# A change to a kernel

A Trainium2 kernel in raw Bass. Each change is traced through the code before it is run; then its result is given, and at the end why.

## The inputs

From the reference program:

~~~python
D_MODEL = 1024
BATCH = 1
SEQ = 512
DEPTH = 1
D_CONV = D_MODEL
CONV_WIDTH = 3
N_HEADS = 16
HEAD_DIM = 64
D_ATTN = N_HEADS * HEAD_DIM
ATTN_PATTERNS = ((128, 1), (512, 4), (2048, 16))
QB = 128
IN_COLS = 4 * D_CONV + 4 * D_ATTN + 2 * D_MODEL
EPS = 1e-6
NEG_INF = -1e30
FORCE_SCORE = 1e9
ROPE_THETA = 500000.0
Q_BLOCK = 128
A_HEADS = 8
A_KV_HEADS = 2
A_HEAD_DIM = 64
A_ROPE_DIM = A_HEAD_DIM // 4
CMP_LEN = 32
CMP_STRIDE = 16
CMP_HIDDEN = 256
SLC_LEN = 64
SLC_TOPK = 16
WINDOW = 512
A_WIDTH = A_HEADS * A_HEAD_DIM
A_KV_WIDTH = A_KV_HEADS * A_HEAD_DIM
B_HEADS = 8
Q_LORA = 256
KV_LORA = 128
B_NOPE = 64
B_ROPE = 32
B_V = 64
B_QK = B_NOPE + B_ROPE
B_WIDTH = B_HEADS * B_V
MIX_WIDTH = A_WIDTH + B_WIDTH
IN_SIZES = (A_WIDTH, A_KV_WIDTH, A_KV_WIDTH, A_KV_WIDTH, A_KV_WIDTH, A_KV_WIDTH, A_KV_WIDTH,
            3 * A_HEADS, Q_LORA, KV_LORA, B_ROPE)
IN_WIDTH = sum(IN_SIZES)
P_HEADS = 8
N_KEYS = 128
N_EXPERTS = N_KEYS * N_KEYS
P_KEY_DIM = 256
P_TOPK = 16
def setup_inputs(seed=0):
    out = dict(first_inputs(seed))
    for name, value in second_inputs(seed + 1).items():
        if name != "x":
            out[name + "_2"] = value
    return out
def setup_inputs(seed=0):
    import zlib
    import numpy as np
    out = dict(_drawn_inputs(seed))
    spreads = {}
    factors = {'norm_g': 3.433,
     'b_merge': 8.0,
     'norm1_gain_2': 3.031,
     'nsa_q_gain_2': 8.0,
     'nsa_kc_gain_2': 8.0,
     'nsa_ks_gain_2': 8.0,
     'nsa_kw_gain_2': 8.0,
     'mla_q_lora_gain_2': 5.789,
     'mla_kv_lora_gain_2': 5.125,
     'mla_q_gain_2': 6.065,
     'mla_k_gain_2': 5.643,
     'out_gain_a_2': 5.417,
     'out_gain_b_2': 5.332,
     'norm2_gain_2': 8.0,
     'peer_w_q_2': 5.375,
     'peer_sub_keys_2': 5.353,
     'peer_u_2': 5.925,
     'peer_v_2': 5.339}
    for name, (base, spread) in spreads.items():
        noise = np.random.default_rng([zlib.crc32(name.encode()), seed]).standard_normal(out[name].shape)
        drawn = base * np.exp(spread * noise) if base else spread * noise
        out[name] = __import__('jax').numpy.asarray(drawn.astype(out[name].dtype))
    for name, factor in factors.items():
        out[name] = (out[name] * factor).astype(out[name].dtype)
    return out
~~~

## The kernel

This version passes the check below. Parts that the changes do not touch are left out, as marked.

~~~python
from contextlib import ExitStack
import concourse.bass as bass
import numpy as np
from concourse import mybir
F32 = mybir.dt.float32
F32R = mybir.dt.float32r
I32 = mybir.dt.int32
U32 = mybir.dt.uint32
ALU = mybir.AluOpType
ACT = mybir.ActivationFunctionType
AX = mybir.AxisListType.X
P = 128
T = 512
TT = T // P
D = 1024
KC = D // P
EPS = 1e-6
NEG = -1e30
LOWEST = -3e38
# ... lines 20 to 26 left out
J_V = J_U + P
GROUPS = 16
GJ = 8
JOBS = J_V + GROUPS * GJ
# ... lines 31 to 34 left out
RING = 4
AHEAD = 2
LATE = 3
N_CMP = 31
CMP_LEN = 32
CMP_STRIDE = 16
QOFF = [0, 128, 384, 768]
# ... lines 42 to 47 stand in the diff
def _consts():
    parts, at = [], 0
# ... lines 50 to 62 left out
    for base in (0, 64):
# ... lines 64 to 77 left out
    for base in (0, 64):
# ... lines 79 to 93 left out
CONSTS = _consts()
# ... lines 95 to 105 left out
class Job:
    def __init__(self, m, i=0, per=RING):
        assert per % RING == 0
        self.n = i * per + m
        self.turn = i * (per // RING) + m // RING
        self.slot = m % RING
        self.parts = (m, i, per)
    def ahead(self, by=AHEAD):
        m, i, per = self.parts
        return Job(m + by, i, per)
def two_layer_kernel(nc, tiles, x_t, consts, gains, alibi, positions, cmp_w1, cmp_w2, w_uq, w_ukv,
                     sub_keys, gates_dram, acts_dram, out):
    ctx = ExitStack()
    with ctx:
        def sem(name):
# ... lines 121 to 127 stand in the diff
        raw = at("raw", 0, [P, RING, D])
        whi = at("whi", 16 * KB, [P, RING, D], F32R)
        wlo = at("wlo", 32 * KB, [P, RING, D], F32R)
        res = at("res", 48 * KB, [P, KC, T])
        act_hi = at("act_hi", 64 * KB, [P, KC, T], F32R)
        act_lo = at("act_lo", 80 * KB, [P, KC, T], F32R)
        place = 96 * KB
        con = at("con", place, [P, CONSTS.shape[1]])
        place = (place + CONSTS.shape[1] * 4 + 31) // 32 * 32
        gain = at("gain", place, [P, N_GAIN])
        place += N_GAIN * 4
        place = (place + 31) // 32 * 32
        def cols(name, n, dt=F32):
            nonlocal place
            t = at(name, place, [P, n], dt)
            place += (n * 4 + 31) // 32 * 32
            return t
        half_b = cols("half_b", 16)
# ... lines 146 to 157 stand in the diff
        prod = at("prod", place, [P, T + 2])
# ... lines 159 to 170 stand in the diff
        ya_lo = at("ya_lo", R + 48 * KB, [P, KC, T], F32R)
# ... lines 172 to 178 left out
        bias = at("bias", A0 + 26 * KB, [P, 2, T])
# ... lines 180 to 198 left out
        ksw = at("ksw", R + 44 * KB, [P, 2, T])
        vsw = at("vsw", R + 48 * KB, [P, 2, T])
        qh = at("qh", R + 52 * KB, [P, 4, T])
# ... lines 202 to 211 left out
        hid = at("hid", R + 72 * KB, [P, 4, 2 * N_CMP])
        hid_rows = at("hid_rows", R + 74 * KB, [P, 2, 256])
        vtb = at("vtb", R + 97.75 * KB, [P, 2, TT, P])
# ... lines 215 to 217 left out
        mv = at("mv", R + 10 * KB, [P, TT, T])
# ... lines 219 to 227 stand in the diff
        pq = at("pq", R + 32 * KB, [P, 16, T])
# ... lines 229 to 252 left out
        bank = [ctx.enter_context(nc.psum_tensor(f"bank{i}", [P, T], F32)) for i in range(8)]
        def k(name, rows=slice(0, P), cols=None):
            a, b = CONST[name]
            return con[rows, a:b] if cols is None else con[rows, a + cols.start:a + cols.stop]
# ... lines 257 to 259 left out
        ident, ones = k("ident"), k("ones")
# ... lines 261 to 280 left out
        stored = sem("stored")
        named = {}
        def S(name):
            if name not in named:
                named[name] = sem(name)
            return named[name]
# ... lines 287 to 290 left out
        def make_lo(dve, j):
            dve.wait_ge(hi_made, j.n + 1)
            dve.tensor_tensor(wlo[:, j.slot, :], raw[:, j.slot, :], whi[:, j.slot, :].bitcast(F32),
                              ALU.subtract).then_inc(lo_made, 1)
        def multiply(pe, j, hi, lo, before=None, chunks=range(KC)):
            if chunks[0] == 0:
                pe.wait_ge(lo_made, j.n + 1 + RING)
                pe.wait_ge(taken[j.slot], j.turn + 1)
# ... lines 299 to 310 left out
        def was_taken(eng, j):
# ... lines 312 to 386 stand in the diff
            if tt:
                pe.wait_ge(S("sel_copied"), tt)
            for n in range(3):
                last = turn(pe, bank[4][:, n * P:(n + 1) * P], sel[:, n, :, :].rearrange("p h k -> p (h k)"), ident)
# ... lines 391 to 393 left out
        def _(sp):
# ... lines 395 to 413 left out
        def _(pool):
# ... lines 415 to 485 left out
        def _(pe):
# ... lines 487 to 608 left out
            def rotate(r_, rows, w, x):
                if r_ >= 2:
                    pe.wait_ge(S("rot_used"), r_ - 1)
                pe.matmul(bank[4 + r_ % 2][rows, :], w, x, start=True, stop=True).then_inc(S("rot_made"), 1)
# ... lines 613 to 620 left out
            for kv in range(2):
                pe.wait_ge(S("hid_made"), kv + 1)
                for half in range(2):
                    last = turn(pe, bank[kv][:, 256 + 64 * half:256 + 64 * half + 2 * N_CMP],
                                        hid_rows[0:2 * N_CMP, kv, half * P:(half + 1) * P],
                                        k("ident", slice(0, 2 * N_CMP), slice(0, 2 * N_CMP)))
                last.then_inc(S("hid_turned"), 1)
# ... lines 628 to 641 stand in the diff
            row_unit(3, 6, high)
            pe.wait_ge(S("latents"), 3)
            row_unit(4, 2, low)
# ... lines 645 to 651 stand in the diff
            rotate(5, all_, k("rot64"), ksw[:, 1, :])
# ... lines 653 to 658 left out
            pe.matmul(bank[3][:, 320:320 + N_CMP], k("rot64"), kcr[:, :], start=True, stop=True).then_inc(S("kc_rot"), 1)
# ... lines 660 to 683 left out
            for p in range(20):
# ... lines 685 to 687 left out
                if 2 <= p < 10:
                    rotate(6 + p - 2, rot_rows, k("rot32", rot_rows), mq[rot_rows, p - 2, :])
                if p == 12:
                    pe.wait_ge(S("kr_scaled"), 1)
                    rotate(14, rot_rows, k("rot32", rot_rows), krg[rot_rows, :])
# ... lines 693 to 699 stand in the diff
                    pe.wait_ge(S("mk_normed"), h - 1)
# ... lines 701 to 714 stand in the diff
                    last.then_inc(sums_made, 1)
            pe.wait_ge(S("means_made"), 4)
# ... lines 717 to 727 stand in the diff
                multiply(pe, Job(J_E + m), act_hi, act_lo, chunk_normed(2 * KC), range(4, KC))
            for m in range(4, KC):
                multiply(pe, Job(J_E + m), act_hi, act_lo)
            for m, chunk in enumerate((0, 6, 7)):
                pe.wait_ge(*((S("sq_added"), 15) if m == 0 else (sq_made, 3 * KC + chunk + 1)))
# ... lines 733 to 794 left out
        def _(act):
# ... lines 796 to 818 left out
            def exps(c, e):
                act.wait_ge(negmax_made, c * 2 + e + 1)
                for qt in range(TT):
                    s = slice(QOFF[qt], QOFF[qt] + QW[qt])
                    act.activation(prob[:, e, s], prob[:, e, s], ACT.Exp, bias=negmax[:, 4 * e + qt:4 * e + qt + 1],
                                   accum_out=den[:, 4 * e + qt:4 * e + qt + 1]).then_inc(probs_exp, 1)
# ... lines 825 to 869 left out
            with act.Fori(0, 4) as i:
                def J(m):
                    return Job(J_B + m, i, 8)
                for h in range(2):
# ... lines 874 to 876 left out
                    act.activation(tg[:, 0, :], bank[0][:, :], ACT.Tanh, scale=0.5,
                                   bias=half_b[:, bass.ds(i * 2 + h, 1)]).then_inc(taken[0], 1)
# ... lines 879 to 881 left out
                    act.activation(tg[:, 1, :], bank[2][:, :], ACT.Tanh, scale=0.5,
                                   bias=half_b[:, bass.ds(i * 2 + h + 8, 1)]).then_inc(taken[2], 1)
                    act.wait_ge(merged, i * 2 + h + 1)
                    act.activation(mg_hi[:, bass.ds(i * 2 + h, 1), :], m1[:, :], ACT.Copy,
                                   scale=0.5).then_inc(mghi_made, 1)
# ... lines 887 to 898 left out
            def copy(dst, src, sm, scale=1.0):
                act.activation(dst, src, ACT.Copy, scale=scale).then_inc(sm, 1)
            def square(dst, src, sm):
                act.activation(dst, src, ACT.Square).then_inc(sm, 1)
            def rotary_tables():
# ... lines 904 to 907 left out
                for j in range(2):
                    act.wait_ge(S("rope_made"), 2 * j + 2)
                    act.activation(rope[:, 2 * j, :], angle_abs[:, j, :], ACT.Sin, scale=-1.0,
                                   bias=k("half_pi")).then_inc(S("rope_made"), 1)
            for m in range(14):
# ... lines 913 to 925 left out
                elif m == 3:
                    act.activation(krg[0:32, :], krg[0:32, :], ACT.Tanh, scale=0.5).then_inc(done, 1)
# ... lines 928 to 942 left out
            for kv in range(2):
                act.wait_ge(S("hid_turned"), kv + 1)
                copy(hid[:, 2 * kv:2 * kv + 2, :],
                     bank[kv][:, 256:384].rearrange("p (h n) -> p h n", h=2)[:, :, 0:2 * N_CMP], S("hid_copied"))
# ... lines 947 to 953 stand in the diff
# ... lines 954 to 963 left out
                else:
# ... lines 965 to 1022 stand in the diff
                copy(act_hi[:, c, :], o_a[:, c, :] if c < 4 else o_b[:, c - 4, :], hi_act)
# ... lines 1024 to 1038 left out
            def activation_of(j, turn):
                act.wait_ge(acts_stored[(j.slot - J_U) % RING], turn * 16 + 16)
# ... lines 1041 to 1111 left out
            def group(g2, slot, last=False):
# ... lines 1113 to 1119 left out
            with act.Fori(0, GROUPS // 2 - 1) as g2:
                group(g2, 0)
# ... lines 1122 to 1131 stand in the diff
            dve.sem_inc(scores_masked, 1)
# ... lines 1133 to 1140 left out
            def reciprocal_of(n, slot):
                dve.wait_ge(roots_made, n)
                dve.reciprocal(rrow[:, slot, :], rrow[:, slot, :]).then_inc(S("newton"), 1)
# ... lines 1144 to 1170 left out
            def mask_scores(c, e):
# ... lines 1172 to 1174 left out
                for qt in range(TT):
                    b, col = QBANK[qt]
                    dve.tensor_tensor_reduce(out=prob[:, e, QOFF[qt]:QOFF[qt] + QW[qt]],
# ... lines 1178 to 1180 left out
                                             accum_out=mx[:, 4 * e + qt:4 * e + qt + 1]).then_inc(scores_masked, 1)
# ... lines 1182 to 1331 left out
            for m in range(1, 14):
# ... lines 1333 to 1339 left out
                if m == 7:
                    dve.wait_ge(S("rope_made"), 6)
                    dve.wait_ge(S("shifted"), 32)
                    for kv in range(2):
                        for grp in range(2):
# ... lines 1345 to 1348 left out
                            pos = gain[:, at0:at0 + CMP_LEN // 2].unsqueeze(2).broadcast_to((P, CMP_LEN // 2, N_CMP))
# ... lines 1350 to 1355 stand in the diff
            dve.wait_ge(ssq_made, 1)
            def by_tile(t, a, b):
                return t.rearrange("p (t n) -> p t n", t=TT)[:, :, a:b]
            for a, b, width in ((0, 12, 64), (12, 13, 256), (13, 14, 128)):
                dve.tensor_scalar(by_tile(ms[:, 0:64], a, b), by_tile(bank[7][:, 0:64], a, b), 1.0 / width, EPS,
                                  ALU.mult, ALU.add).then_inc(ms_made, 1)
# ... lines 1362 to 1408 left out
                dve.tensor_scalar(diag[0:N_CMP, grp, 0:N_CMP], k("ident", slice(0, N_CMP), slice(0, N_CMP)),
                                  rstd[0:N_CMP, grp:grp + 1], None, ALU.mult).then_inc(diag_made, 1)
# ... lines 1411 to 1420 left out
            dve.tensor_tensor(kc_tmp[:, :], bank[3][:, 320:320 + N_CMP], at_ends(1), ALU.mult).then_inc(S("kc_step"), 1)
            dve.tensor_tensor(kcr[:, :], kcr[:, :], at_ends(0), ALU.mult).then_inc(S("kc_step"), 1)
            dve.wait_ge(S("kc_step"), 2)
            dve.tensor_tensor(kcr[:, :], kcr[:, :], kc_tmp[:, :], ALU.add).then_inc(S("kc_roped"), 1)
            r96 = slice(64, 96)
            for h in range(8):
                if h == 7:
                    dve.wait_ge(S("mla_sums_made"), 8)
                    dve.tensor_scalar(by_tile(ms[:, 0:64], 0, 8), by_tile(bank[6][:, 128:192], 0, 8), 1.0 / 96, EPS,
                                      ALU.mult, ALU.add).then_inc(ms_made, 1)
# ... lines 1431 to 1433 left out
            dve.tensor_scalar(krg[r96, :], krg[r96, :], g("mk", 0, r96), None, ALU.mult).then_inc(S("kr_scaled"), 1)
            dve.wait_ge(S("kr_scaled"), 1)
            apply_rope(14, krg[r96, :], r96, 1)
            dve.wait_ge(S("mla_sums_made"), 16)
# ... lines 1438 to 1471 stand in the diff
            dve.wait_ge(S("kr_spread"), 1)
            for h in range(9):
                if h < 8:
                    diag_unit(6 + h, 8 + h)
                if h:
                    dve.wait_ge(row_made, 7 + h)
# ... lines 1478 to 1530 stand in the diff
                make_act_lo(o_a[:, c, :], 2 * KC, c)
            invert(5, 1)
            split_activations(lambda kc: (o_b[:, kc - 4, :], o_b[:, kc - 4, :]), "out", 1, 2 * KC, 4, 4)
            for m in range(8):
                j = Job(J_E + m)
                result_of(dve, j)
                dve.tensor_tensor(res[:, m, :], res[:, m, :], bank[j.slot][:, :], ALU.add).then_inc(taken[j.slot], 1)
# ... lines 1538 to 1557 left out
            step = S("route_step")
# ... lines 1559 to 1704 left out
    part = {n: w_in[8 * j:8 * j + 8] for j, n in enumerate("xc bg cg zc q k v za gc ga".split())}
# ... lines 1706 to 1709 left out
    cut = np.cumsum([0, 512, 128, 128, 128, 128, 128, 128, 24, 256, 128, 32])
    q, kc, vc, ks, vs, kw, vw, gt, cq, ckv, kr = (w2[:, cut[j]:cut[j + 1]] for j in range(11))
    order = [h for c in range(4) for h in (c, c + 4)]
    qh = q.reshape(D, 8, 64)[:, order].reshape(D, 512)
# ... lines 1714 to 1772 left out
~~~

## The check

Each version is built for the chip and then run in the instruction-level simulator with its race detector on. The run must end, and the outputs must be finite and agree with the reference within bounds. A version can fail by a data race, a semaphore race, a deadlock, NaN or inf, wrong values, a read of memory that it has not written, or a refusal by the build. The simulator fills memory that was never written with NaN and refuses most reads of bytes that still belong to an earlier tile. The race detector takes semaphore waits and drains, with what follows from them, as order. Queue order serves between TensorE's matmuls and transposes, except in the row-tile case below; on another engine it does not order a compute instruction's write after an earlier compute instruction's read, whatever the distance. It also counts as data races, when nothing orders them, two engines on one PSUM bank and 32-partition quadrant, reads included; two matmuls from different row tiles of one tiling mode into one bank and quadrant; and two Pool instructions in which different Q7 cores both read or both write the same 16 partitions, the cores being counted from each operand's start partition. A wait on an engine's compute instruction covers its earlier compute instructions. Most reads of SBUF or PSUM bytes last written under another tensor's name are refused, padding included.

## Change 1, to the kernel above

~~~diff
--- before.py
+++ after.py
@@ -42,6 +42,9 @@
 QW = [128, 256, 384, 512]
 QALL = 1280
 QBANK = [(0, 0), (0, 128), (1, 0), (2, 0)]
+PAIR_STEPS = [[(0, 0), (1, 128)], [(2, 0)], [(3, 0)]]
+PAIR_AT = [(0, 384), (384, 384), (768, 512)]
+MASKED = [4, 6, 8]
 SCALE_A = 64.0 ** -0.5
 SCALE_B = 96.0 ** -0.5
 CONST = {}
@@ -121,7 +124,7 @@
             return ctx.enter_context(nc.semaphore(name))
         KB = 1024
         base = nc.sbuf_base if isinstance(nc.sbuf_base, int) else 0
-        base = (base + 63) // 64 * 64
+        base = (base + 255) // 256 * 256
         def at(name, place, shape, dt=F32):
             return nc.alloc_sbuf_tensor_at(name, shape, dt, offset=base + int(place))
         ROW = 2 * KB
@@ -146,12 +149,12 @@
         neg_half = cols("neg_half", 64)
         ms = cols("ms", 64)
         rstd = cols("rstd", 64)
-        mx = cols("mx", 24)
+        mx = cols("mx", 32)
         negmax = cols("negmax", 24)
         waited = cols("waited", 2)
-        den = cols("den", 24)
-        inv = cols("inv", 24)
-        factor = cols("factor", 24)
+        den = cols("den", 32)
+        inv = cols("inv", 32)
+        factor = cols("factor", 32)
         rq_a = cols("rq_a", 32)
         rq_b = cols("rq_b", 32)
         gate = cols("gate", TT * 24)
@@ -159,12 +162,12 @@
         m1 = at("m1", place, [P, T])
         cprob = cols("cprob", 2 * P)
         kcr = cols("kcr", N_CMP)
-        kc_sq = cols("kc_sq", N_CMP)
-        kc_tmp = cols("kc_tmp", N_CMP)
+        kc_sq = cprob[:, 0:N_CMP]
+        kc_tmp = cprob[:, 32:32 + N_CMP]
         vcs = cols("vcs", P)
         w2s = at("w2s", place, [P, 2, 2, 64])
         place += 1024
-        R = (place + 31) // 32 * 32
+        R = (place + 63) // 64 * 64
         yc_hi = at("yc_hi", R, [P, KC, T], F32R)
         yc_lo = at("yc_lo", R + 16 * KB, [P, KC, T], F32R)
         ya_hi = at("ya_hi", R + 32 * KB, [P, KC, T], F32R)
@@ -219,9 +222,11 @@
         sqb = at("sqb", R + 18 * KB, [P, 2, T])
         mq = at("mq", 64 * KB, [P, 8, T])
         mk = at("mk", 80 * KB, [P, 8, T])
-        prob3 = at("prob3", R + 18 * KB, [P, 3, QALL])
-        probT2 = at("probT2", R + 60 * KB, [P, 2, TT, T])
+        pair_prob = [[at(f"pair_prob{n}_{e}", R + a * KB, [P, QALL]) for e, a in enumerate(places)]
+                     for n, places in enumerate([(18, 23), (28, 60), (65, 70), (0, 5)])]
         cprobT = at("cprobT", R + 76 * KB, [P, T])
+        cmp_prob = cprob[:, :].rearrange("p (t e n) -> p t e n", t=TT, e=2)
+        cmp_real = cmp_prob[:, :, :, 0:N_CMP]
         o_a = at("o_a", R + 33 * KB, [P, 4, T])
         o_b = at("o_b", R + 90 * KB, [P, 4, T])
         sqo = at("sqo", R + 78 * KB, [P, 4, T])
@@ -312,75 +317,77 @@
             eng.wait_ge(taken[j.slot], j.turn + 2)
         def turn(pe, out, x, unit):
             return pe.transpose(out, x, unit)
-        PASSES = []
+        half = [slice(0, 64), slice(64, P)]
+        PAIRS = []
         for c in range(4):
-            for grp in range(2):
-                rows = slice(64 * grp, 64 * grp + 64)
-                for b in range(2):
-                    PASSES.append(dict(
-                        q=qh[rows, c, :], k=ksw[rows, b, :], v=[vtb[:, b, kb, rows] for kb in range(TT)],
-                        rows=rows, rq=(rq_a, 2 * c + grp), gate=(c + 4 * grp, 1 + b), first=(b == 0), last=False,
-                        head=2 * c + grp if b else None, chunk=c, group=grp, opens=(b == 0 and grp == 0),
-                        closes=(b == 1 and grp == 1)))
-        for h in range(8):
-            rows = slice(64 * (h % 2), 64 * (h % 2) + 64)
-            PASSES.append(dict(
-                q=mq[0:96, h, :], k=mk[0:96, h, :], v=[mv[:, kb, 64 * h:64 * h + 64] for kb in range(TT)],
-                rows=rows, rq=(rq_b, h), gate=None, first=True, last=True, head=None, chunk=4 + h // 2,
-                opens=(h % 2 == 0), closes=(h % 2 == 1)))
-        def rq_col(x, tt):
-            t, h = x["rq"]
-            return t[:, tt * 8 + h:tt * 8 + h + 1]
-        def pass_scores(pe, p):
-            x = PASSES[p]
-            if p:
-                pe.wait_ge(S("p_masked"), 4 * p)
-                heads = sum(y["head"] is not None for y in PASSES[:p])
-                if heads:
-                    pe.wait_ge(S("c_masked"), 4 * heads)
+            for b in range(2):
+                PAIRS.append(dict(
+                    q=[qh[half[e], c, :] for e in range(2)], k=[ksw[half[e], b, :] for e in range(2)],
+                    v=[[vtb[:, b, kb, half[e]] for kb in range(TT)] for e in range(2)],
+                    rq=(rq_a, 2 * c), gate=3 * c + 1 + b, first=(b == 0), last=False, cmp=c if b else None,
+                    chunk=c, closes=(b == 1)))
+        for j in range(4):
+            PAIRS.append(dict(
+                q=[mq[0:96, 2 * j + e, :] for e in range(2)], k=[mk[0:96, 2 * j + e, :] for e in range(2)],
+                v=[[mv[:, kb, 64 * (2 * j + e):64 * (2 * j + e) + 64] for kb in range(TT)] for e in range(2)],
+                rq=(rq_b, 2 * j), gate=None, first=True, last=True, cmp=None, chunk=4 + j, closes=True))
+        def score_bank(i, step, e):
+            return bank[2 * ((3 * i + step) % 2) + e]
+        def pair_col(i, e, qt):
+            return 8 * (i % 3) + 2 * qt + e
+        def pair_scores(pe, i, step):
+            x = PAIRS[i]
+            before = 3 * i + step - 2
+            if before >= 0:
+                pe.wait_ge(S("p_masked"), 8 * (before // 3) + MASKED[before % 3])
+                y = PAIRS[before // 3]
+                if y["cmp"] is not None and before % 3 == 0:
+                    pe.wait_ge(S("c_scaled_in"), 2 * y["cmp"] + 2)
+            for qt, col in PAIR_STEPS[step]:
+                for e in range(2):
+                    last = pe.matmul(score_bank(i, step, e)[:, col:col + QW[qt]], x["q"][e][:, qt * P:(qt + 1) * P],
+                                     x["k"][e][:, 0:QW[qt]], start=True, stop=True)
+            if step == 0 and x["cmp"] is not None:
+                for qt in range(TT):
+                    for e in range(2):
+                        last = pe.matmul(score_bank(i, step, e)[:, 384 + 32 * qt:384 + 32 * qt + N_CMP],
+                                         x["q"][e][:, qt * P:(qt + 1) * P], kcr[half[e], :], start=True, stop=True)
+            last.then_inc(S("p_scores"), 1)
+        def pair_turn(pe, i, e):
+            pe.wait_ge(S("p_scaled"), 8 * i + 4 * e + 4)
+            for step in range(3):
+                t = 6 * i + 3 * e + step
+                if t >= 2:
+                    pe.wait_ge(S("p_copied"), t - 1)
+                for qt, col in PAIR_STEPS[step]:
+                    for kb in range(qt + 1):
+                        last = turn(pe, bank[4 + t % 2][:, col + kb * P:col + (kb + 1) * P],
+                                    pair_prob[i % 4][e][:, QOFF[qt] + kb * P:QOFF[qt] + (kb + 1) * P], ident)
+                last.then_inc(S("p_turned"), 1)
+        def cmp_turn(pe, c):
+            pe.wait_ge(S("c_scaled"), c + 1)
+            if c:
+                pe.wait_ge(S("c_copied"), c)
             for qt in range(TT):
-                b, col = QBANK[qt]
-                pe.matmul(bank[b][:, col:col + QW[qt]], x["q"][:, qt * P:(qt + 1) * P], x["k"][:, 0:QW[qt]],
-                          start=True, stop=True).then_inc(S("p_scores"), 1)
-            if x["head"] is not None:
-                for qt in range(TT):
-                    last = pe.matmul(bank[0][:, 384 + 32 * qt:384 + 32 * qt + N_CMP],
-                                     x["q"][:, qt * P:(qt + 1) * P], kcr[x["rows"], :], start=True, stop=True)
-                last.then_inc(S("c_scores"), 1)
-        def pass_turn(pe, p):
-            x = PASSES[p]
-            pe.wait_ge(S("p_scaled"), 4 * p + 4)
-            if p:
-                pe.wait_ge(S("p_copied"), 4 * p)
+                last = turn(pe, bank[7][0:64, qt * P:(qt + 1) * P], cprob[:, 64 * qt:64 * qt + 64], ident)
+            last.then_inc(S("c_turned"), 1)
+        def pair_mix(pe, i):
+            x = PAIRS[i]
+            pe.wait_ge(S("p_copied"), 6 * i + 6)
+            if x["first"] and x["chunk"]:
+                pe.wait_ge(S("o_taken"), x["chunk"])
             for qt in range(TT):
-                b, col = QBANK[qt]
                 for kb in range(qt + 1):
-                    last = turn(pe, bank[3 + b][:, col + kb * P:col + (kb + 1) * P],
-                                        prob3[:, p % 3, QOFF[qt] + kb * P:QOFF[qt] + (kb + 1) * P], ident)
-                last.then_inc(S("p_turned"), 1)
-            if x["head"] is not None:
-                h = x["head"]
-                pe.wait_ge(S("c_scaled"), 4 * h + 4)
-                if h:
-                    pe.wait_ge(S("c_copied"), h)
-                for qt in range(TT):
-                    last = turn(pe, bank[7][0:N_CMP, qt * P:(qt + 1) * P],
-                                        cprob[:, P * (h % 2) + 32 * qt:P * (h % 2) + 32 * qt + N_CMP], ident)
-                last.then_inc(S("c_turned"), 1)
-        def pass_mix(pe, p):
-            x = PASSES[p]
-            rows = x["rows"]
-            pe.wait_ge(S("p_copied"), 4 * p + 4)
-            if x["opens"] and x["chunk"]:
-                pe.wait_ge(S("o_taken"), x["chunk"])
-            for kb in range(TT):
-                last = pe.matmul(bank[6][rows, kb * P:T], x["v"][kb], probT2[:, p % 2, kb, kb * P:T],
-                                 start=(x["first"] and kb == 0), stop=(x["last"] and kb == TT - 1))
-            if x["head"] is not None:
-                pe.wait_ge(S("c_copied"), x["head"] + 1)
-                grp = x["group"]
-                last = pe.matmul(bank[6][rows, :], vcs[0:N_CMP, 64 * grp:64 * grp + 64], cprobT[0:N_CMP, :],
-                                 start=False, stop=True)
+                    at_ = QOFF[qt] + kb * P
+                    for e in range(2):
+                        last = pe.matmul(bank[6][half[e], qt * P:(qt + 1) * P], x["v"][e][kb],
+                                         pair_prob[i % 4][e][:, at_:at_ + P],
+                                         start=(x["first"] and qt == 0), stop=(x["last"] and qt == TT - 1 and kb == qt))
+            if x["cmp"] is not None:
+                pe.wait_ge(S("c_copied"), x["cmp"] + 1)
+                for e in range(2):
+                    rows = slice(32 * e, 32 * e + N_CMP)
+                    last = pe.matmul(bank[6][half[e], :], vcs[rows, half[e]], cprobT[rows, :], start=False, stop=True)
             last.then_inc(S("p_mixed"), 1)
         def turn_selection(pe, tt):
             pe.wait_ge(S("selected"), tt + 1)
@@ -628,14 +635,14 @@
             pe.wait_ge(S("hid_copied"), 2)
             pe.wait_ge(S("w2_landed"), 16)
             for grp in range(2):
-                for half in range(2):
-                    pe.matmul(bank[3][64 * grp:64 * grp + 64, 0:N_CMP], w2s[:, 0, half, :],
-                              hid[:, half, grp * N_CMP:(grp + 1) * N_CMP], start=(half == 0), stop=(half == 1))
+                for part in range(2):
+                    pe.matmul(bank[3][64 * grp:64 * grp + 64, 0:N_CMP], w2s[:, 0, part, :],
+                              hid[:, part, grp * N_CMP:(grp + 1) * N_CMP], start=(part == 0), stop=(part == 1))
             for grp in range(2):
-                for half in range(2):
-                    last = pe.matmul(bank[3][0:N_CMP, 64 + 64 * grp:128 + 64 * grp],
-                                     hid[:, 2 + half, grp * N_CMP:(grp + 1) * N_CMP], w2s[:, 1, half, :],
-                                     start=(half == 0), stop=(half == 1))
+                for part in range(2):
+                    last = pe.matmul(bank[3][32 * grp:32 * grp + N_CMP, 64 + 64 * grp:128 + 64 * grp],
+                                     hid[:, 2 + part, grp * N_CMP:(grp + 1) * N_CMP], w2s[:, 1, part, :],
+                                     start=(part == 0), stop=(part == 1))
             last.then_inc(S("kc_made"), 1)
             pe.wait_ge(S("latents"), 2)
             row_unit(2, 6, low)
@@ -645,7 +652,7 @@
             row_unit(5, 2, high)
             for c in range(2, 4):
                 rotate(c, all_, k("rot64"), qh[:, c, :])
-            pe.wait_ge(S("kc_copied"), 3)
+            pe.wait_ge(S("kc_copied"), 4)
             pe.matmul(bank[7][0:N_CMP, 96:98], kc_sq[:, :], halves, start=True, stop=True).then_inc(ssq_made, 1)
             pe.wait_ge(S("kw_normed"), 2)
             rotate(4, all_, k("rot64"), ksw[:, 0, :])
@@ -693,7 +700,8 @@
             pe.wait_ge(S("roped"), 6)
             pe.wait_ge(S("kc_roped"), 1)
             pe.wait_ge(S("prod_taken"), 20)
-            pass_scores(pe, 0)
+            for step in range(3):
+                pair_scores(pe, 0, step)
             pe.wait_ge(S("rot_used"), 15)
             for h in range(8):
                 if h >= 2:
@@ -701,14 +709,21 @@
                 row_unit(6 + h, 4 + h % 2, slice(0, 96))
             pe.wait_ge(S("roped"), 15)
             pe.wait_ge(S("mk_normed"), 8)
-            pass_scores(pe, 1)
-            for p in range(len(PASSES)):
-                if p + 2 < len(PASSES):
-                    pass_scores(pe, p + 2)
-                pass_turn(pe, p)
-                if p:
-                    pass_mix(pe, p - 1)
-                if p == 18:
+            for step in range(3):
+                pair_scores(pe, 1, step)
+            for i in range(len(PAIRS)):
+                if i + 2 < len(PAIRS):
+                    pair_scores(pe, i + 2, 0)
+                    pair_scores(pe, i + 2, 1)
+                pair_turn(pe, i, 0)
+                if PAIRS[i]["cmp"] is not None:
+                    cmp_turn(pe, PAIRS[i]["cmp"])
+                if i + 2 < len(PAIRS):
+                    pair_scores(pe, i + 2, 2)
+                pair_turn(pe, i, 1)
+                if i:
+                    pair_mix(pe, i - 1)
+                if i == 9:
                     pe.wait_ge(S("o_squared"), 4)
                     for c in range(4):
                         last = add_squares(7, sqo[:, c, :], c == 0, c == 3)
@@ -717,11 +732,11 @@
             for c in range(3):
                 pe.wait_ge(S("o_squared"), 5 + c)
                 add_squares(7, sqo[:, c, :], c == 0)
-            pe.wait_ge(S("p_masked"), 4 * len(PASSES))
+            pe.wait_ge(S("p_masked"), 8 * len(PAIRS))
             for m in range(4):
                 multiply(pe, Job(J_E + m), act_hi, act_lo, chunk_normed(2 * KC), range(4))
                 if m == 0:
-                    pass_mix(pe, len(PASSES) - 1)
+                    pair_mix(pe, len(PAIRS) - 1)
                     pe.wait_ge(S("o_squared"), 8)
                     add_squares(7, sqo[:, 3, :], last=True).then_inc(sums_made, 1)
             for m in range(4):
@@ -947,7 +962,9 @@
             act.wait_ge(S("kc_made"), 1)
             copy(kcr[:, :], bank[3][:, 0:N_CMP], S("kc_copied"))
             square(kc_sq[:, :], bank[3][:, 0:N_CMP], S("kc_copied"))
-            copy(vcs[0:N_CMP, :], bank[3][0:N_CMP, 64:192], S("kc_copied"))
+            for grp in range(2):
+                rows = slice(32 * grp, 32 * grp + N_CMP)
+                copy(vcs[rows, 64 * grp:64 * grp + 64], bank[3][rows, 64 + 64 * grp:128 + 64 * grp], S("kc_copied"))
             for p in range(20):
                 act.wait_ge(S("prod_made"), p + 1)
                 b = bank[p % 2]
@@ -965,58 +982,56 @@
                     copy(mv[:, p - 16, :], b[:, :], S("prod_taken"))
             act.wait_ge(S("roped"), 15)
             copy(mk[64:96, :, :], krg[64:96, :].unsqueeze(1).broadcast_to((32, 8, T)), S("kr_spread"))
-            def pass_exp(p):
-                x, s3 = PASSES[p], 4 * (p % 3)
-                act.wait_ge(S("p_negmax"), p + 1)
+            def pair_exp(i, e):
+                if e == 0:
+                    act.wait_ge(S("p_negmax"), i + 1)
                 for qt in range(TT):
                     s = slice(QOFF[qt], QOFF[qt] + QW[qt])
-                    act.activation(prob3[:, p % 3, s], prob3[:, p % 3, s], ACT.Exp,
-                                   bias=negmax[:, s3 + qt:s3 + qt + 1],
-                                   accum_out=den[:, s3 + qt:s3 + qt + 1]).then_inc(S("p_exp"), 1)
-                if x["head"] is not None:
-                    h = x["head"]
-                    act.wait_ge(S("c_negmax"), h + 1)
-                    c0 = 16 + 4 * (h % 2)
-                    for qt in range(TT):
-                        s = slice(P * (h % 2) + 32 * qt, P * (h % 2) + 32 * qt + N_CMP)
-                        act.activation(cprob[:, s], cprob[:, s], ACT.Exp, bias=negmax[:, c0 + qt:c0 + qt + 1],
-                                       accum_out=den[:, c0 + qt:c0 + qt + 1]).then_inc(S("c_exp"), 1)
-            def pass_copy(p):
-                x = PASSES[p]
-                act.wait_ge(S("p_turned"), 4 * p + 2)
-                copy(probT2[:, p % 2, 0, 0:256], bank[3][:, 0:256], S("p_copied"))
-                copy(probT2[:, p % 2, 1, P:2 * P], bank[3][:, 256:384], S("p_copied"))
-                for qt in (2, 3):
-                    act.wait_ge(S("p_turned"), 4 * p + qt + 1)
-                    copy(probT2[:, p % 2, 0:qt + 1, qt * P:(qt + 1) * P],
-                         bank[2 + qt][:, 0:QW[qt]].rearrange("p (k q) -> p k q", q=P), S("p_copied"))
-                if x["head"] is not None:
-                    act.wait_ge(S("c_turned"), x["head"] + 1)
-                    if x["head"]:
-                        act.wait_ge(S("p_mixed"), p - 1)
-                    copy(cprobT[0:N_CMP, :], bank[7][0:N_CMP, :], S("c_copied"))
-            def pass_out(p):
-                x = PASSES[p]
+                    n = pair_col(i, e, qt)
+                    act.activation(pair_prob[i % 4][e][:, s], pair_prob[i % 4][e][:, s], ACT.Exp,
+                                   bias=negmax[:, n:n + 1], accum_out=den[:, n:n + 1]).then_inc(S("p_exp"), 1)
+            def cmp_exp(c):
+                act.wait_ge(S("c_shifted"), c + 1)
+                act.activation(cmp_real, cmp_real, ACT.Exp).then_inc(S("c_exp"), 1)
+            def pair_copy(i, e):
+                for step in range(3):
+                    t = 6 * i + 3 * e + step
+                    a, n = PAIR_AT[step]
+                    act.wait_ge(S("p_turned"), t + 1)
+                    copy(pair_prob[i % 4][e][:, a:a + n], bank[4 + t % 2][:, 0:n], S("p_copied"))
+            def cmp_copy(c):
+                act.wait_ge(S("c_turned"), c + 1)
+                if c:
+                    act.wait_ge(S("p_mixed"), 2 * c)
+                copy(cprobT[0:64, :], bank[7][0:64, :], S("c_copied"))
+            def pair_out(i):
+                x = PAIRS[i]
                 if x["closes"]:
-                    act.wait_ge(S("p_mixed"), p + 1)
+                    act.wait_ge(S("p_mixed"), i + 1)
                     c = x["chunk"]
                     if c == 4:
                         act.wait_ge(sums_made, 4)
                     square(sqo[:, c % 4, :], bank[6][:, :], S("o_squared"))
                     copy(o_a[:, c, :] if c < 4 else o_b[:, c - 4, :], bank[6][:, :], S("o_taken"))
-            pass_exp(0)
-            for p in range(len(PASSES)):
-                if p + 1 < len(PASSES):
-                    pass_exp(p + 1)
-                if p >= 2:
-                    pass_out(p - 2)
-                pass_copy(p)
-                if p == 19:
+            pair_exp(0, 0)
+            pair_exp(0, 1)
+            for i in range(len(PAIRS)):
+                for e in range(2):
+                    if i + 1 < len(PAIRS):
+                        pair_exp(i + 1, e)
+                        if e and PAIRS[i + 1]["cmp"] is not None:
+                            cmp_exp(PAIRS[i + 1]["cmp"])
+                    pair_copy(i, e)
+                if PAIRS[i]["cmp"] is not None:
+                    cmp_copy(PAIRS[i]["cmp"])
+                if i:
+                    pair_out(i - 1)
+                if i == 9:
                     root(4, 0, 7, 512)
             for c in range(4):
                 act.wait_ge(normed, 2 * KC + c + 1)
                 copy(act_hi[:, c, :], o_a[:, c, :], hi_act)
-            pass_out(len(PASSES) - 1)
+            pair_out(len(PAIRS) - 1)
             root(5, 1, 7, 512)
             for c in range(4, 8):
                 act.wait_ge(normed, 2 * KC + c + 1)
@@ -1122,10 +1137,10 @@
                 group(g2, 1)
             group(GROUPS // 2 - 1, 0)
             group(GROUPS // 2 - 1, 1, last=True)
-            for slot in range(RING):
-                was_taken(act, Job(JOBS - RING + slot))
-            act.dma_start(out, res[:, :, :]).then_inc(stored, 16)
-            act.wait_ge(stored, 16)
+            for dc in range(KC):
+                was_taken(act, Job(JOBS - KC + dc))
+                act.dma_start(out[:, dc, :], res[:, dc, :]).then_inc(stored, 16)
+            act.wait_ge(stored, 16 * KC)
         @block.vector
         def _(dve):
             dve.sem_inc(lo_made, RING)
@@ -1350,6 +1365,7 @@
                             dve.tensor_tensor(kp[:, kv, :, grp * N_CMP:(grp + 1) * N_CMP], src, pos, ALU.add)\
                                 .then_inc(S("kp_made"), 1)
             dve.wait_ge(S("gates_turned"), 1)
+            dve.memset(cmp_prob[:, :, :, N_CMP:32], 0.0).then_inc(S("c_padded"), 1)
             dve.tensor_scalar(gate[:, :], bank[6][:, 0:TT * 24], 0.5, 0.5, ALU.mult, ALU.add).then_inc(S("gates_made"), 1)
             for m in (12, 13):
                 make_lo(dve, Job(J_D + m).ahead(RING))
@@ -1438,34 +1454,67 @@
             dve.tensor_scalar(by_tile(ms[:, 0:64], 8, 16), by_tile(bank[7][:, 128:192], 8, 16), 1.0 / 96, EPS,
                               ALU.mult, ALU.add).then_inc(ms_made, 1)
             causal, cmask = k("causal"), k("cmp_mask")
-            def pass_mask(p):
-                x, s3 = PASSES[p], 4 * (p % 3)
-                for qt in range(TT):
-                    b, col = QBANK[qt]
-                    dve.wait_ge(S("p_scores"), 4 * p + max(qt + 1, 2))
-                    if qt == 0 and x["head"] is not None:
-                        dve.wait_ge(S("c_scores"), x["head"] + 1)
-                    dve.tensor_tensor_reduce(out=prob3[:, p % 3, QOFF[qt]:QOFF[qt] + QW[qt]],
-                                             in0=bank[b][:, col:col + QW[qt]], in1=causal[:, T - QW[qt]:T],
-                                             scale=rq_col(x, qt), scalar=LOWEST, op0=ALU.add, op1=ALU.max,
-                                             accum_out=mx[:, s3 + qt:s3 + qt + 1]).then_inc(S("p_masked"), 1)
-                if x["head"] is not None:
-                    h = x["head"]
-                    c0 = 16 + 4 * (h % 2)
-                    for qt in range(TT):
-                        dve.tensor_tensor_reduce(out=cprob[:, P * (h % 2) + 32 * qt:P * (h % 2) + 32 * qt + N_CMP],
-                                                 in0=bank[0][:, 384 + 32 * qt:384 + 32 * qt + N_CMP],
-                                                 in1=cmask[:, N_CMP * qt:N_CMP * (qt + 1)], scale=rq_col(x, qt),
-                                                 scalar=LOWEST, op0=ALU.add, op1=ALU.max,
-                                                 accum_out=mx[:, c0 + qt:c0 + qt + 1]).then_inc(S("c_masked"), 1)
-                dve.wait_ge(S("p_masked"), 4 * p + 4)
-                dve.tensor_scalar(negmax[:, s3:s3 + 4], mx[:, s3:s3 + 4], -1.0, None, ALU.mult).then_inc(S("p_negmax"), 1)
-                if x["head"] is not None:
-                    dve.wait_ge(S("c_masked"), 4 * h + 4)
-                    dve.tensor_scalar(negmax[:, c0:c0 + 4], mx[:, c0:c0 + 4], -1.0, None, ALU.mult)\
-                        .then_inc(S("c_negmax"), 1)
+            def pair_mask(i, step):
+                x = PAIRS[i]
+                rq, h = x["rq"]
+                dve.wait_ge(S("p_scores"), 3 * i + step + 1)
+                if step == 0 and i >= 4:
+                    dve.wait_ge(S("p_mixed"), i - 3)
+                for e in range(2):
+                    for qt, col in PAIR_STEPS[step]:
+                        n = pair_col(i, e, qt)
+                        dve.tensor_tensor_reduce(out=pair_prob[i % 4][e][:, QOFF[qt]:QOFF[qt] + QW[qt]],
+                                                 in0=score_bank(i, step, e)[:, col:col + QW[qt]],
+                                                 in1=causal[:, T - QW[qt]:T],
+                                                 scale=rq[:, qt * 8 + h + e:qt * 8 + h + e + 1], scalar=LOWEST,
+                                                 op0=ALU.add, op1=ALU.max,
+                                                 accum_out=mx[:, n:n + 1]).then_inc(S("p_masked"), 1)
+                if step == 0 and x["cmp"] is not None:
+                    c = x["cmp"]
+                    if c:
+                        dve.wait_ge(S("c_turned"), c)
+                    for e in range(2):
+                        by = rq[:, :].rearrange("p (t h) -> p t h", t=TT)[:, :, h + e:h + e + 1]
+                        dve.tensor_tensor(cmp_real[:, :, e, :],
+                                          score_bank(i, step, e)[:, 384:512]
+                                          .rearrange("p (t n) -> p t n", t=TT)[:, :, 0:N_CMP],
+                                          by.broadcast_to((P, TT, N_CMP)), ALU.mult).then_inc(S("c_scaled_in"), 1)
+                if step == 2:
+                    a = pair_col(i, 0, 0)
+                    dve.wait_ge(S("p_masked"), 8 * i + 8)
+                    dve.tensor_scalar(negmax[:, a:a + 8], mx[:, a:a + 8], -1.0, None, ALU.mult)\
+                        .then_inc(S("p_negmax"), 1)
+                    if x["cmp"] is not None:
+                        cmp_mask(x["cmp"])
+            def by_head(t, a=24):
+                return t[:, a:a + 8].rearrange("p (t e) -> p t e", t=TT)
+            def cmp_mask(c):
+                n = 3 * c
+                dve.wait_ge(S("c_scaled_in"), 2 * c + 2)
+                dve.tensor_tensor(cmp_real, cmp_real, cmask.rearrange("p (t n) -> p t n", t=TT).unsqueeze(2)
+                                  .broadcast_to((P, TT, 2, N_CMP)), ALU.add).then_inc(S("c_masked"), 1)
+                dve.wait_ge(S("c_masked"), 2 * c + 1)
+                dve.tensor_reduce(by_head(mx), cmp_real, AX, ALU.max).then_inc(S("c_masked"), 1)
+                dve.wait_ge(S("c_masked"), 2 * c + 2)
+                dve.tensor_tensor(cmp_real, cmp_real, by_head(mx).unsqueeze(3).broadcast_to((P, TT, 2, N_CMP)),
+                                  ALU.subtract).then_inc(S("c_shifted"), 1)
+            def cmp_scale(c):
+                step = S("c_step")
+                dve.wait_ge(S("c_exp"), c + 1)
+                dve.tensor_reduce(by_head(den), cmp_real, AX, ALU.add).then_inc(step, 1)
+                dve.wait_ge(step, 4 * c + 1)
+                dve.reciprocal(inv[:, 24:32], den[:, 24:32]).then_inc(step, 1)
+                dve.wait_ge(step, 4 * c + 2)
+                dve.tensor_tensor(by_head(factor), by_head(inv), gates_of(3 * c), ALU.mult).then_inc(step, 1)
+                dve.wait_ge(step, 4 * c + 3)
+                dve.tensor_scalar(factor[:, 24:26], factor[:, 24:26], k("valid"), None, ALU.mult).then_inc(step, 1)
+                dve.wait_ge(step, 4 * c + 4)
+                dve.tensor_tensor(cmp_real, cmp_real, by_head(factor).unsqueeze(3).broadcast_to((P, TT, 2, N_CMP)),
+                                  ALU.mult).then_inc(S("c_scaled"), 1)
             dve.wait_ge(S("rq_made"), 1)
-            pass_mask(0)
+            dve.wait_ge(S("c_padded"), 1)
+            for step in range(3):
+                pair_mask(0, step)
             dve.wait_ge(rstd_made, 4)
             dve.tensor_scalar(by_tile(rq_b[:, :], 0, 8), by_tile(rstd[:, 0:64], 0, 8), SCALE_B, None,
                               ALU.mult).then_inc(S("rq_made"), 1)
@@ -1478,53 +1527,40 @@
                     dve.tensor_tensor(mk[0:96, h - 1, :], mk[0:96, h - 1, :], bank[4 + (h - 1) % 2][0:96, :], ALU.mult)\
                         .then_inc(S("mk_normed"), 1)
             dve.wait_ge(S("rq_made"), 2)
-            def gates_of(h, branch):
-                return gate[:, :].rearrange("p (t n) -> p t n", t=TT)[:, :, 3 * h + branch:3 * h + branch + 1]\
-                    .rearrange("p t n -> p (t n)")
-            def pass_scale(p):
-                x, s3 = PASSES[p], 4 * (p % 3)
-                dve.wait_ge(S("p_exp"), 4 * p + 4)
-                dve.reciprocal(inv[:, s3:s3 + 4], den[:, s3:s3 + 4]).then_inc(S("p_inv"), 1)
+            def gates_of(n):
+                return gate[:, :].rearrange("p (t e n) -> p t e n", t=TT, e=2)[:, :, :, n:n + 1]\
+                    .rearrange("p t e n -> p t (e n)")
+            def pair_scale(i):
+                x, a = PAIRS[i], pair_col(i, 0, 0)
+                dve.wait_ge(S("p_exp"), 8 * i + 8)
+                dve.reciprocal(inv[:, a:a + 8], den[:, a:a + 8]).then_inc(S("p_inv"), 1)
                 by = inv
-                if x["gate"]:
-                    dve.wait_ge(S("p_inv"), p + 1)
-                    dve.tensor_tensor(factor[:, s3:s3 + 4], inv[:, s3:s3 + 4], gates_of(*x["gate"]), ALU.mult)\
+                dve.wait_ge(S("p_inv"), i + 1)
+                if x["gate"] is not None:
+                    dve.tensor_tensor(by_head(factor, a), by_head(inv, a), gates_of(x["gate"]), ALU.mult)\
                         .then_inc(S("p_factor"), 1)
-                    dve.wait_ge(S("p_factor"), p + 1)
+                    dve.wait_ge(S("p_factor"), i + 1)
                     by = factor
-                else:
-                    dve.wait_ge(S("p_inv"), p + 1)
-                for qt in range(TT):
-                    s = slice(QOFF[qt], QOFF[qt] + QW[qt])
-                    dve.tensor_scalar(prob3[:, p % 3, s], prob3[:, p % 3, s], by[:, s3 + qt:s3 + qt + 1], None,
-                                      ALU.mult).then_inc(S("p_scaled"), 1)
-                if x["head"] is not None:
-                    h = x["head"]
-                    c0 = 16 + 4 * (h % 2)
-                    dve.wait_ge(S("c_exp"), 4 * h + 4)
-                    dve.reciprocal(inv[:, c0:c0 + 4], den[:, c0:c0 + 4]).then_inc(S("c_step"), 1)
-                    dve.wait_ge(S("c_step"), 3 * h + 1)
-                    dve.tensor_tensor(factor[:, c0:c0 + 4], inv[:, c0:c0 + 4], gates_of(x["gate"][0], 0), ALU.mult)\
-                        .then_inc(S("c_step"), 1)
-                    dve.wait_ge(S("c_step"), 3 * h + 2)
-                    dve.tensor_tensor(factor[:, c0:c0 + 1], factor[:, c0:c0 + 1], k("valid"), ALU.mult)\
-                        .then_inc(S("c_step"), 1)
-                    dve.wait_ge(S("c_step"), 3 * h + 3)
+                for e in range(2):
                     for qt in range(TT):
-                        s = slice(P * (h % 2) + 32 * qt, P * (h % 2) + 32 * qt + N_CMP)
-                        dve.tensor_scalar(cprob[:, s], cprob[:, s], factor[:, c0 + qt:c0 + qt + 1], None, ALU.mult)\
-                            .then_inc(S("c_scaled"), 1)
-            pass_mask(1)
-            for p in range(len(PASSES)):
-                pass_scale(p)
-                if p + 2 < len(PASSES):
-                    pass_mask(p + 2)
-                if p == 20:
+                        s = slice(QOFF[qt], QOFF[qt] + QW[qt])
+                        n = pair_col(i, e, qt)
+                        dve.tensor_scalar(pair_prob[i % 4][e][:, s], pair_prob[i % 4][e][:, s], by[:, n:n + 1], None,
+                                          ALU.mult).then_inc(S("p_scaled"), 1)
+                if x["cmp"] is not None:
+                    cmp_scale(x["cmp"])
+            for step in range(3):
+                pair_mask(1, step)
+            for i in range(len(PAIRS)):
+                pair_scale(i)
+                if i + 2 < len(PAIRS):
+                    for step in range(3):
+                        pair_mask(i + 2, step)
+                if i == 10:
                     reciprocal_of(4, 0)
-                if p == 21:
                     improve(4, 0)
-                if p >= 22:
-                    for c in (2 * p - 44, 2 * p - 43):
+                if i == 11:
+                    for c in range(4):
                         dve.scalar_tensor_tensor(out=o_a[:, c, :], in0=o_a[:, c, :], scalar=g("out", c),
                                                  in1=rrow[:, 0, :], op0=ALU.mult, op1=ALU.mult).then_inc(normed, 1)
             for c in range(4):
~~~

### Trace

1. Hunks in order.
 - New tables `PAIR_STEPS`, `PAIR_AT`, `MASKED`.
 - Base rounding goes to 256 bytes; `mx`, `den`, `inv`, `factor` widen to 32 columns.
 - `kc_sq` and `kc_tmp` become views of `cprob`; R rounds to 64.
 - `prob3` and `probT2` become eight `pair_prob` tensors of 5 KiB.
 - 24 passes become 12 pairs; scores use banks 0–3, turns 4–5, `bank[7]` the compressed turn, `bank[6]` the mix.
 - The second compressed-V group moves to partitions 32–62; `kc_copied` becomes 4.
 - PE, ACT and DVE loops are rewritten.
 - The output store is split into eight DMAs.
 - A memset fills the padding columns of `cprob`.

2. Space: four widenings add 4 × 32 = 128 bytes, and the two views remove 2 × 128. Growth is only rounding, under 256 bytes.

3. Do the `pair_prob` places collide? QALL × 4 = 5120 bytes. In KiB from R they hold 18–28, 28–33, 60–65, 65–75 and 0–10. Live neighbours are `mv` 10–18, `o_a` 33–41, `ksw` 44–48, `qh` 52–60, `cprobT` 76–78, `sqo` 78–86. None overlaps. `hid` at 72 is read by PE before `kc_made`, long before pair 2. Tensor lines such as 180–198 and 202–211 are left out, so other tenants of 0–10 or 23–28 may be unseen.

4. `cprob` aliases. `kc_sq` is columns 0–30, `kc_tmp` 32–62; the memset writes column 31 of each 32. No byte is shared, and all are written under `cprob`. `m1` and `prod` start at the same place and belong to the earlier layer. The first `cmp_real` write is in `pair_mask(1, 0)`, after `p_scores` 4, which PE issues after its `kc_sq` matmul and after `kc_roped`. Padding is read only after `c_scaled`, and DVE waited on `c_padded`.

5. Do row tiles meet in one bank? Scores with e=0 use rows 0–63 and e=1 rows 64–127. `score_bank` gives banks 2x and 2x+1, so e fixes the bank's parity. In `pair_mix` the V matmuls use all 128 rows, with e choosing partitions 0–63 or 64–127. The compressed ones use row tiles 0 and 32, but write quadrants 0–1 and 2–3. The collision needs one bank and one quadrant, so none arises.

6. Score bank reuse. Pair 0: steps 0 and 1 wait for nothing; step 2 has `before`=0 and waits `p_masked` 4, which is two query tiles times two heads. Pair 1 steps wait 6, 8, then 12 plus `c_scaled_in` 2. Pair 11: `before` 31, 32, 33 give 86, 88, 92. `MASKED` 4, 6, 8 agrees. Bank 3 is new to scores at pair 0 step 1: its ACT reads precede `kc_copied` 4 and its DVE reads precede `kc_roped`, both waited for.

7. Can pair 0 step 2 hang? PE stalls until DVE reaches `pair_mask(0)`. The last printed DVE waits before that are `mla_sums_made` 16, `kr_scaled`, `rq_made` 1 and `c_padded`. PE from `roped` 6 onward makes none of these, so their producers come earlier.

8. Softmax scratch. `pair_col` runs 0–23, with 24–31 for the compressed branch. Reuse is after three pairs: `pair_mask(3)` follows `pair_scale(1)`, whose `p_exp` 16 covers ACT's reads of `negmax` 0–7 and, through `p_negmax`, the read of `mx`. `cmp_mask` reuses `mx[24:32]` only after `c_turned` c, which follows the previous chain.

9. In-place transposition: does ACT overwrite what PE still reads? Step 0 turns bytes of columns 0–383 and `PAIR_AT[0]` copies into 0–383, after `p_turned` t+1. Steps 1 and 2 use 384–767 and 768–1279. Each copy lands on exactly its own turned source. Bank 4+t%2 is reused after `p_copied` t−1, hence after copy t−2.

10. Slot i%4 is rewritten after `p_mixed` i−3: pair 4 waits 1, pair 11 waits 8. Is that a cycle? DVE at trip i waits for mix(i−2), which PE does at trip i−1. That trip needs `pair_scale(i-1)`, step 0 of mask i+1 and ACT's copies of i−1; ACT needs `p_negmax` i+1. All precede on DVE. ACT's `cmp_copy(3)` waits `p_mixed` 6, made at PE trip 6. `o_taken` c comes from ACT trip 2c, while mix(2c) is at PE trip 2c+1. No cycle forms.

11. PSUM bits in `bank[6]`. Only qt=0, kb=0 has `start`, clearing the bank on that half's quadrants. Tile (1,0) then finds clear bits and overwrites, (1,1) adds. The second pair and the compressed matmul add. The Trainium skill's PSUM page gives this rule: without the first flag, an element is added where its bit is set and overwritten where clear.

12. Compressed values: `cprob` column 64t+32e+n turns into partition 32e+n, matching `vcs[32e:32e+31]`. `gates_of` indexes 12e+3c+b, equal to 3(c+4e)+b. `valid` multiplies `factor[24:26]`, query tile 0 of both heads. `c_step` counts 4c+1 to 4c+4 match four increments. A fully masked row shifts to zeros and stays finite. Patterns keep three free dimensions.

13. Tail: sums for `o_a` need `o_squared` 4 from ACT trip 8, and `pair_out(8)` waits `sums_made` 4. Later squares overwrite `bank[7]` after `root(4)`: PE has waited on copies of pairs 10 and 11, which ACT issues after it. The Trainium skill describes ScalarE's queue as strict FIFO. The `improve` body is left out; the `p_inv` 12 wait then covers it before `rrow` is used.

14. Output: jobs JOBS−8 to JOBS−1 wait `taken` turn+2, and the last wait is 128, the full total. That job dc adds to `res[:, dc, :]` is in left-out lines, though 16 groups of 8 jobs fit eight output chunks.

15. The loop variable `half` inside `_(pe)` is local there; `pair_scores` and `pair_mix` use the outer list.

16. No printed line yields a fault. The riskiest access is ACT's copy back into `pair_prob`, closed by `act.wait_ge(S("p_turned"), t + 1)`. The remaining risk is unseen tenants of the new places. The version is expected to pass.

Verdict before the run: it passes the check (chance of passing: 77 in 100).

### Result

The version passed the check. It also gave the right result on a Trainium2 chip.

## Why change 1 passed

A near version deadlocked:

~~~text
DeadlockException: Deadlock detected!
simulate(): machine quiescent with 38 timeline(s) still parked — deadlock:
  core 0 I-13044: parked on SemWait { wait: SyncWait { sync_type: semaphore, id: 110, ant_name: Some("lo_made"), wait_mode: sem_ge_reg, wait_value: None, wait_reg: Some("SP_tmp_192") }, receive_overhead_ns: 0 }
  core 0 I-2116: parked on SemWait { wait: SyncWait { sync_type: semaphore, id: 202, ant_name: Some("c_scaled_in"), wait_mode: sem_ge_imm, wait_value: Some(4), wait_reg: None }, receive_overhead_ns: 29 }
[cut]
~~~

From that version to this one:

~~~diff
--- before.py
+++ after.py
@@ -383,5 +383,5 @@
                         last = pe.matmul(bank[6][half[e], qt * P:(qt + 1) * P], x["v"][e][kb],
                                          pair_prob[i % 4][e][:, at_:at_ + P],
-                                         start=(x["first"] and kb == 0), stop=(x["last"] and kb == qt))
+                                         start=(x["first"] and qt == 0), stop=(x["last"] and qt == TT - 1 and kb == qt))
             if x["cmp"] is not None:
                 pe.wait_ge(S("c_copied"), x["cmp"] + 1)
@@ -717,9 +717,9 @@
                     pair_scores(pe, i + 2, 1)
                 pair_turn(pe, i, 0)
+                if PAIRS[i]["cmp"] is not None:
+                    cmp_turn(pe, PAIRS[i]["cmp"])
                 if i + 2 < len(PAIRS):
                     pair_scores(pe, i + 2, 2)
                 pair_turn(pe, i, 1)
-                if PAIRS[i]["cmp"] is not None:
-                    cmp_turn(pe, PAIRS[i]["cmp"])
                 if i:
                     pair_mix(pe, i - 1)
~~~

The easiest place to break is the loop between the tensor and vector queues over the compressed branch. At tensor trip i=1, `pair_scores(pe, i + 2, 2)` is pair 3, step 2. Its `before` is 9, so it waits for `p_masked` 28 and `c_scaled_in` 4. The vector queue reaches `c_scaled_in` 4 only in `pair_mask(3, 0)`, after `dve.wait_ge(S("c_turned"), c)` with c=1. That count comes from `cmp_turn` of chunk 0, also tensor trip 1.

Here `cmp_turn(pe, PAIRS[i]["cmp"])` stands before `pair_scores(pe, i + 2, 2)`. Its `c_scaled` 1 comes from `pair_scale(1)`, ahead of `pair_mask(3, 0)`, so the chain closes. In the near version it stood after, so each queue waited for the other. The message's `c_scaled_in` with `wait_value: Some(4)` fits exactly; I-2116 is likely that tensor wait, and the parked `lo_made` wait likely follows from it. The rule comes from the code's own queue order.

The near version also set `start` on every query tile. By the PSUM page, each such matmul clears the whole bank's bits on its quadrants, so pair 1 would overwrite tiles 0 to 2 of pair 0's sum (not run). `x["first"] and qt == 0` avoids that.

The trace in hindsight. The forecast was right. Step 11 closed the `start` flag correctly, and step 9 the in-place copies. The deciding order was not traced. Step 10 says "No cycle forms" without following `c_turned` into `c_scaled_in`; its conclusion holds only because `cmp_turn` precedes step 2, which it never names.

False in step 10: "`o_taken` c comes from ACT trip 2c, while mix(2c) is at PE trip 2c+1". That holds through c=4. For c=5, `pair_out(8)` runs at ACT trip 9 and mix(9) at PE trip 10.

False in step 5 for pairs 8 to 11: "Scores with e=0 use rows 0–63 and e=1 rows 64–127". There both heads use rows 0–95 of `mq` and `mk`. Both start at row 0 and write separate banks, so the conclusion of step 5 stands.

Step 3 names `hid` but omits `hid_rows`, at 74–76 KiB, which overlaps a pair 2 buffer at 70–75; PE reads it earlier.

Steps 3, 4, 7, 13 and 14 lean on left-out lines; the pass settles their doubts.

To carry over. When scores for a later unit are issued ahead on one queue, follow each wait, including those on side branches such as `c_scaled_in`, through the other queue's waits, and check that the increment they finally need is issued before the waiting instruction. When several column ranges of one PSUM bank are still being summed, also check that only the first matmul per quadrant carries `start`.
